# A change to a kernel

A Trainium2 kernel in Tile for eight cores. Each change is traced through the code before it is run; then its result is given, and at the end why.

## The inputs

From the reference program:

~~~python
D_MODEL = 1024
BATCH = 1
SEQ = 2048
DEPTH = 2
N_MIXERS = 2
N_GLA = (DEPTH + 1) // N_MIXERS
N_RWKV = DEPTH // N_MIXERS
GLA_HEADS = 4
GLA_KEY_WIDTH = D_MODEL // 2
GLA_VAL_WIDTH = D_MODEL
GLA_DK = GLA_KEY_WIDTH // GLA_HEADS
GLA_DV = GLA_VAL_WIDTH // GLA_HEADS
GLA_GATE_RANK = 16
GLA_GATE_NORMALIZER = 16.0
GLA_CHUNK = 64
GLA_IN = 2 * GLA_KEY_WIDTH + 2 * GLA_VAL_WIDTH + GLA_GATE_RANK
RWKV_HEAD = 64
RWKV_WIDTH = D_MODEL
RWKV_HEADS = RWKV_WIDTH // RWKV_HEAD
RWKV_DECAY_RANK = 64
RWKV_ICLR_RANK = 64
RWKV_IN = 4 * RWKV_WIDTH + RWKV_DECAY_RANK + RWKV_ICLR_RANK
RMS_EPS = 1e-6
GN_EPS = 64e-5
kernel_name = "hybrid_gla_rwkv7_interleaved"
_first_inputs = setup_float32
_narrow_inputs = setup_float32
~~~

The reference program's inputs, by name, type and shape, before any split over the cores:

~~~text
x: bfloat16 [1, 2048, 1024]
gla_pre_norm: bfloat16 [1, 1024]
gla_w_in: bfloat16 [1, 1024, 3088]
gla_w_alpha_up: bfloat16 [1, 16, 512]
gla_b_alpha: bfloat16 [1, 512]
gla_head_norm: bfloat16 [1, 256]
gla_w_out: bfloat16 [1, 1024, 1024]
gla_post_norm: bfloat16 [1, 1024]
rwkv_pre_norm: bfloat16 [1, 1024]
rwkv_w_in: bfloat16 [1, 1024, 4224]
rwkv_mu: bfloat16 [1, 4224]
rwkv_w0: bfloat16 [1, 1024]
rwkv_w_decay_up: bfloat16 [1, 64, 1024]
rwkv_a0: bfloat16 [1, 1024]
rwkv_w_iclr_up: bfloat16 [1, 64, 1024]
rwkv_k_k: bfloat16 [1, 1024]
rwkv_k_a: bfloat16 [1, 1024]
rwkv_r_k: bfloat16 [1, 16, 64]
rwkv_ln_w: bfloat16 [1, 1024]
rwkv_ln_b: bfloat16 [1, 1024]
rwkv_w_out: bfloat16 [1, 1024, 1024]
rwkv_post_norm: bfloat16 [1, 1024]
~~~

## The kernel

This version passes the check below. Parts that the changes do not touch are left out, as marked.

~~~python
from concourse import mybir
import concourse.bass as bass
from contextlib import nullcontext
from itertools import chain
ACT = mybir.ActivationFunctionType
ALU = mybir.AluOpType
BF = mybir.dt.bfloat16
F32 = mybir.dt.float32
U8 = mybir.dt.uint8
RG8 = [list(range(8))]
SHARD = ("core_a", "core_b", "hbm")
NRING = 9
EM05 = 0.6065306597126334
LN256 = 5.545177444479562
def input_shard_spec():
    return {"x": (None, SHARD, None)}
def kernel(tc, ins, outs):
    nc = tc.nc
    V, S, G, T = nc.vector, nc.scalar, nc.gpsimd, nc.tensor
    pid = nc.partition_id()
    with (
        tc.sbuf_pool(name="cst", bufs=1) as cst,
        tc.sbuf_pool(name="wk", bufs=2) as wk,
        tc.sbuf_pool(name="ring", bufs=NRING) as ring,
        tc.psum_pool(name="pw", bufs=8) as pwk,
    ):
        def ct(name, shape, dt=BF):
            return cst.tile(shape, dt, name=name)
        def pa(dt=F32):
            return pwk.tile([128, 512], F32, name="pwf", tag="pw")
        def pw(dt=F32):
            if dt is BF:
                return pwk.tile([128, 1024], BF, name="pwb", tag="pw")
            return pwk.tile([128, 512], F32, name="pwf", tag="pw")
        def act_set(nm):
            return tc.keep_in_program_order(S.preload_act_table_set(nm))
        gpcm = tc.sbuf_pool(name="gla", bufs=1, reuse_waits="tile")
        gp = gpcm.__enter__()
        xs = gp.tile([128, 2, 1024], BF, name="xs")
        gwd = ins["gla_w_in"][0].rearrange("(k p) c -> p k c", p=128)
        rwd = ins["rwkv_w_in"][0].rearrange("(k p) c -> p k c", p=128)
        gwo_d = ins["gla_w_out"][0].rearrange("(k p) c -> p k c", p=128)
        rwo_d = ins["rwkv_w_out"][0].rearrange("(k p) c -> p k c", p=128)
        order = [("g", gwd, c) for c in (512, 1024, 1536, 0, 2048, 2560)] + [("go", gwo_d, c) for c in (0, 512)]
        order += [("r", rwd, c) for c in (1024, 1536, 0, 2048, 3072, 512, 2560, 3584)] + [("ro", rwo_d, c) for c in (0, 512)]
        wtile = {}
        nxt = [0]
        def prefetch(k):
            for _ in range(k):
                if nxt[0] < len(order):
                    nm, src, c = order[nxt[0]]
                    t = ring.tile([128, 8, 512], BF, name="wg", tag="wg")
                    nc.sync.dma_start(out=t[:], in_=src[:, :, c:c + 512])
                    wtile[nm, c] = t
                    nxt[0] += 1
        def wsl(nm, k, c, n):
            return wtile[nm, c // 512 * 512][:, k, c % 512:c % 512 + n]
        for n in range(2):
            nc.sync.dma_start(out=xs[:, n, :], in_=ins["x"][0, n * 128:(n + 1) * 128, :])
        prow0 = gp.tile([10, 128], BF, name="prow0")
        nc.scalar.dma_start(out=prow0[0:8, :], in_=ins["gla_pre_norm"][0].rearrange("(n p) -> n p", p=128))
        nc.scalar.dma_start(out=prow0[8:10, :], in_=ins["gla_head_norm"][0].rearrange("(n p) -> n p", p=128))
        gad = gp.tile([128, 8, 16], BF, name="gad")
        nc.sync.dma_start(out=gad[:], in_=gwd[:, :, 3072:3088])
        wau = gp.tile([17, 512], BF, name="wau")
        nc.scalar.dma_start(out=wau[0:16, :], in_=ins["gla_w_alpha_up"][0])
        nc.scalar.dma_start(out=wau[16:17, :], in_=ins["gla_b_alpha"][0:1, :])
        prefetch(6)
        prow = gp.tile([89, 128], BF, name="prow")
        off = {"gpre": 0, "hn": 8}
        o = 10
        for nm, src, k in (
            ("gpre2", ins["rwkv_pre_norm"][0], 8), ("mu", ins["rwkv_mu"][0], 33),
            ("a0", ins["rwkv_a0"][0], 8), ("kk", ins["rwkv_k_k"][0], 8), ("ka", ins["rwkv_k_a"][0], 8),
            ("rk", ins["rwkv_r_k"][0].flatten(), 8), ("lnw", ins["rwkv_ln_w"][0], 8), ("lnb", ins["rwkv_ln_b"][0], 8),
        ):
            nc.sync.dma_start(out=prow[o - 10:o - 10 + k, :], in_=src.rearrange("(n p) -> n p", p=128))
            off[nm] = o
            o += k
        prefetch(2)
        gpost = ct("gpost", [128, 1024])
        gpost2 = ct("gpost2", [128, 1024])
        wdu = ct("wdu", [65, 1024])
        wic = ct("wic", [128, 1024])
        rwl = ct("rwl", [128, 8, 128])
        def rstd_of(ss, n, nm, eps=1e-6):
            k = ss.shape[-1]
            l = wk.tile([128, k], F32, name=nm + "l")
            S.activation(out=l[:], in_=ss, func=ACT.Ln, scale=1.0 / n, bias=eps)
            r = wk.tile([128, k], F32, name=nm + "r")
            S.activation(out=r[:], in_=l[:], func=ACT.Exp, scale=-0.5)
            return r
        ident = ct("ident", [128, 128])
        G.memset(ident[:], 1.0)
        G.affine_select(out=ident[:], in_=ident[:], compare_op=ALU.is_equal, fill=0.0, base=0, pattern=[[-1, 128]], channel_multiplier=1)
        pc = ct("pc", [128, 99], F32)
        adT = gp.tile([17, 256], BF, name="adT")
        G.memset(adT[:], 1.0)
        def P(nm, i):
            return pc[:, off[nm] + i:off[nm] + i + 1]
        def gain_evac(dst, ps, nm):
            p8 = ps[:].rearrange("p (d t) -> p d t", d=8)
            V.tensor_tensor(out=dst[:, 0:4, :], in0=p8[:, 0:4, :], in1=pc[:, off[nm]:off[nm] + 4].unsqueeze(2).to_broadcast([128, 4, 128]), op=ALU.mult)
            for d in range(4, 8):
                S.activation(out=dst[:, d, :], in_=p8[:, d, :], func=ACT.Copy, scale=P(nm, d))
        junk = gp.tile([128, 1024], BF, name="junk")
        ss1 = gp.tile([128, 2], F32, name="ss1")
        hh = gp.tile([128, 2, 1024], BF, name="hh")
        hT = gp.tile([128, 8, 256], BF, name="hT")
        act_set("natural_log_exp_and_others")
        V.scalar_tensor_tensor(out=junk[:], in0=xs[:, 0, :], scalar=1.0, in1=xs[:, 0, :], op0=ALU.mult, op1=ALU.mult, accum_out=ss1[:, 0:1])
        S.activation(out=hh[:, 1, :], in_=xs[:, 1, :], func=ACT.Square, accum_out=ss1[:, 1:2])
        rs = rstd_of(ss1[:], 1024, "r1")
        for n in range(2):
            V.tensor_scalar(out=hh[:, n, :], in0=xs[:, n, :], scalar1=rs[:, n:n + 1], scalar2=None, op0=ALU.mult)
        pps = pw(BF)
        T.transpose(pps[0:128, 0:10], prow0[:], ident[0:10, 0:10])
        V.tensor_copy(out=pc[:, 0:10], in_=pps[:, 0:10])
        for n in range(2):
            ps = pw(BF)
            for d in range(8):
                T.transpose(ps[:, d * 128:(d + 1) * 128], hh[:, n, d * 128:(d + 1) * 128], ident[:])
            gain_evac(hT[:, :, n * 128:(n + 1) * 128], ps, "gpre")
        ps = pw()
        for k in range(8):
            T.matmul(ps[0:16, 0:256], lhsT=gad[:, k, :], rhs=hT[:, k, :], start=k == 0, stop=k == 7)
        V.tensor_copy(out=adT[0:16, :], in_=ps[0:16, 0:256])
        gtri = ct("gtri", [128, 3, 128])
        mle = gtri[:, 1, :]
        mgt = gtri[:, 2, :]
        mlt = ct("mlt", [128, 128])
        G.memset(gtri[:], 1.0)
        G.memset(mlt[:], 1.0)
        G.affine_select(out=mle, in_=mle, compare_op=ALU.is_ge, fill=0.0, base=0, pattern=[[1, 128]], channel_multiplier=-1)
        G.affine_select(out=mgt, in_=mgt, compare_op=ALU.is_gt, fill=0.0, base=0, pattern=[[-1, 128]], channel_multiplier=1)
        G.affine_select(out=mlt[:], in_=mlt[:], compare_op=ALU.is_gt, fill=0.0, base=0, pattern=[[1, 128]], channel_multiplier=-1)
        V.tensor_scalar(out=gtri[0:64, 0, :], in0=gtri[0:64, 1, :], scalar1=-1.0, scalar2=None, op0=ALU.add)
        V.tensor_copy(out=gtri[64:128, 0, :], in_=gtri[64:128, 1, :])
        rtri = ct("rtri", [128, 3, 128])
        G.memset(rtri[:], 0.0)
        mask5 = ct("mask5", [128, 320])
        istk = ct("istk", [128, 128])
        G.memset(istk[:], 0.0)
        blk = ct("blk", [128, 128])
        G.memset(blk[:], 0.0)
        selz = ct("selz", [128, 32])
        G.memset(selz[:], 0.0)
        for h in range(2):
            r = slice(64 * h, 64 * h + 64)
            for i, m in enumerate((mle, mlt[:], mgt)):
                V.tensor_copy(out=rtri[r, i, r], in_=m[r, r])
            for i, (m, sg) in enumerate(((mlt[:], -1.0), (mle, 1.0), (mlt[:], -1.0), (mle, 1.0), (mgt, -1.0))):
                V.tensor_scalar(out=mask5[r, 64 * i:64 * i + 64], in0=m[r, r], scalar1=sg, scalar2=None, op0=ALU.mult)
            V.tensor_copy(out=istk[r, 0:64], in_=ident[r, r])
            G.memset(blk[r, r], 1.0)
            G.memset(selz[r, 14 + h:15 + h], 1.0)
        nident = ct("nident", [128, 128])
        V.tensor_scalar(out=nident[:], in0=ident[:], scalar1=-1.0, scalar2=None, op0=ALU.mult)
        cmat = ct("cmat", [128, 128])
        V.scalar_tensor_tensor(out=cmat[:], in0=blk[:], scalar=-1.0 / 64, in1=ident[:], op0=ALU.mult, op1=ALU.add)
        bones = ct("bones", [128, 128])
        V.tensor_scalar(out=bones[:], in0=blk[:], scalar1=0.5, scalar2=None, op0=ALU.mult)
        bsel = ct("bsel", [16, 8, 128])
        G.memset(bsel[:], 1.0)
        G.affine_select(out=bsel[:].rearrange("p j (h f) -> p j h f", h=2), in_=bsel[:].rearrange("p j (h f) -> p j h f", h=2), compare_op=ALU.is_equal, fill=0.0, base=0,
                        pattern=[[-2, 8], [-1, 2], [0, 64]], channel_multiplier=1)
        gmask = gp.tile([128, 4, 128], U8, name="gmask")
        for h in range(4):
            V.tensor_copy(out=gmask[:, h, :], in_=mle)
        lmt = ct("lmt", [128, 8, 8], F32)
        G.memset(lmt[:], 1.0)
        G.affine_select(out=lmt[:], in_=lmt[:], compare_op=ALU.is_ge, fill=0.0, base=-1, pattern=[[1, 8], [-1, 8]], channel_multiplier=0)
        lms = ct("lms", [128, 1, 8], F32)
        V.tensor_copy(out=lms[:], in_=lmt[:, bass.ds(pid, 1), :])
        pen = ct("pen", [128, 1, 8], F32)
        V.tensor_scalar(out=pen[:], in0=lms[:], scalar1=-1.0, scalar2=1e4, op0=ALU.add, op1=ALU.mult)
        atts = [gp.tile([128, 4, 128], BF, name=f"att{n}") for n in range(2)]
        for n in range(2):
            G.memset(atts[n][:], 0.0)
        wdt = ct("wdt", [65, 256])
        G.memset(wdt[:], 1.0)
        hrec = ct("hrec", [128, 9, 8])
        G.memset(hrec[:, 0, :], 0.0)
        G.memset(wic[0:64, :], 0.0)
        def late_params():
            pps = pw(BF)
            T.transpose(pps[0:128, 0:89], prow[:], ident[0:89, 0:89])
            V.tensor_copy(out=pc[:, 10:99], in_=pps[:, 0:89])
            V.tensor_scalar(out=omu, in0=pc[:, off["mu"]:off["mu"] + 33], scalar1=-1.0, scalar2=1.0, op0=ALU.mult, op1=ALU.add)
            V.tensor_scalar(out=oka, in0=pc[:, off["ka"]:off["ka"] + 8], scalar1=-1.0, scalar2=1.0, op0=ALU.mult, op1=ALU.add)
            V.tensor_scalar(out=hlnw, in0=pc[:, off["lnw"]:off["lnw"] + 8], scalar1=0.5, scalar2=None, op0=ALU.mult)
            V.tensor_scalar(out=hlnb, in0=pc[:, off["lnb"]:off["lnb"] + 8], scalar1=0.5, scalar2=None, op0=ALU.mult)
            V.tensor_scalar(out=ha0, in0=pc[:, off["a0"]:off["a0"] + 8], scalar1=0.5, scalar2=None, op0=ALU.mult)
            V.tensor_scalar(out=hhn, in0=pc[:, off["hn"]:off["hn"] + 2], scalar1=0.5, scalar2=None, op0=ALU.mult)
        der = ct("der", [128, 72], F32)
        omu, oka, hlnw, hlnb, hhn, ha0 = der[:, 0:33], der[:, 33:41], der[:, 41:49], der[:, 49:57], der[:, 57:59], der[:, 59:67]
        x1 = ct("x1", [128, 2, 1024], F32)
        h2T = ct("h2T", [128, 8, 257])
        hsnd = ct("hsnd", [128, 8])
        if True:
            kT = gp.tile([128, 4, 256], BF, name="kT")
            qT = gp.tile([128, 4, 256], BF, name="qT")
            def feat_proj(base, dst, sc, h2):
                ps = pa()
                for hq in range(2):
                    h = 2 * h2 + hq
                    for k in range(8):
                        T.matmul(ps[:, hq * 256:(hq + 1) * 256], lhsT=wsl("g", k, base + h * 128, 128), rhs=hT[:, k, :], start=k == 0, stop=k == 7)
                V.tensor_scalar(out=dst[:, 2 * h2:2 * h2 + 2, :], in0=ps[:].rearrange("p (a b) -> p a b", a=2), scalar1=sc, scalar2=None, op0=ALU.mult)
            vt = gp.tile([128, 2, 1024], BF, name="vt")
            def v_proj(n, hf):
                ps = pa()
                for k in range(8):
                    T.matmul(ps[:], lhsT=hT[:, k, n * 128:(n + 1) * 128], rhs=wsl("g", k, 1024 + hf * 512, 512), start=k == 0, stop=k == 7)
                (V.tensor_copy if hf else S.copy)(out=vt[:, n, hf * 512:(hf + 1) * 512], in_=ps[:])
            feat_proj(512, kT, 1.0, 0)
            ls = gp.tile([128, 2, 512], BF, name="ls")
            for n in range(2):
                ps = pw()
                T.matmul(ps[:], lhsT=adT[:, n * 128:(n + 1) * 128], rhs=wau[:], start=True, stop=True)
                az = gp.tile([128, 512], F32, name="az", bufs=2)
                S.activation(out=az[:], in_=ps[:], func=ACT.Abs)
                S.activation(out=az[:], in_=az[:], func=ACT.Exp, scale=-1.0)
                l1 = gp.tile([128, 512], F32, name="l1", bufs=2)
# ... lines 225 to 227 left out
            EQ = gp.tile([128, 4, 256], BF, name="EQ")
            EK = gp.tile([128, 4, 256], BF, name="EK")
            EI = gp.tile([128, 4, 256], BF, name="EI")
            EE = gp.tile([128, 4, 256], BF, name="EE")
            dl = gp.tile([128, 2, 4], F32, name="dl")
            edl = gp.tile([128, 2, 4], F32, name="edl")
            def cums(n, ty):
# ... lines 235 to 242 left out
                elif ty == 1:
                    V.tensor_scalar(out=dl[:, n, :], in0=p4[:, :, 127], scalar1=1.0 / 16, scalar2=None, op0=ALU.mult)
                    S.activation(out=EI[:, :, tsl], in_=p4, func=ACT.Exp, scale=1.0 / 16)
                else:
                    S.activation(out=EE[:, :, tsl], in_=p4, func=ACT.Exp, scale=1.0 / 16)
                    V.tensor_tensor(out=EE[:, :, tsl], in0=kT[:, :, tsl], in1=EE[:, :, tsl], op=ALU.mult)
# ... lines 249 to 254 left out
            dsnd = gp.tile([128, 4], F32, name="dsnd")
            V.tensor_tensor(out=dsnd[:], in0=dl[:, 0, :], in1=dl[:, 1, :], op=ALU.add)
            drcv = gp.tile([128, 8, 4], F32, name="drcv")
            with tc.collective(replica_groups=RG8, shared_outs=[drcv[:]], sems=1) as cc:
                (sem,) = cc.sems
                inc = cc.remote_dma_broadcast_einops(drcv[:], dsnd[:], remote_sem=sem, repeat="R p f -> S p R f")
                cc.wait_inc(sem, inc, acquire=[drcv[:]])
            v_proj(0, 1)
            kendt = gp.tile([128, 2, 512], BF, name="kendt")
            for n in range(2):
                ps = pw(BF)
                for h in range(4):
                    T.transpose(ps[:, h * 128:(h + 1) * 128], EE[:, h, n * 128:(n + 1) * 128], ident[:])
                (V.tensor_copy if n else S.copy)(out=kendt[:, n, :], in_=ps[:, 0:512])
            v_proj(1, 1)
            S0 = gp.tile([128, 4, 256], BF, name="S0")
            snd = gp.tile([128, 1024], BF, name="snd")
            for h2 in range(2):
                for n in range(2):
# ... lines 274 to 277 left out
                    if n == 0:
                        S.copy(out=S0[:, 2 * h2:2 * h2 + 2, :], in_=ps[:].rearrange("p (a b) -> p a b", a=2))
                    else:
                        for hq in range(2):
                            h = 2 * h2 + hq
                            V.scalar_tensor_tensor(out=snd[:, h * 256:(h + 1) * 256], in0=S0[:, h, :], scalar=edl[:, 1, h:h + 1], in1=ps[:, hq * 256:(hq + 1) * 256], op0=ALU.mult, op1=ALU.add)
            rcv = gp.tile([128, 8, 1024], BF, name="rcv")
            with tc.collective(replica_groups=RG8, shared_outs=[rcv[:]], sems=1) as cc:
                (sem,) = cc.sems
                inc = cc.remote_dma_broadcast_einops(rcv[:], snd[:], remote_sem=sem, repeat="R p f -> S p R f")
                cc.wait_inc(sem, inc, acquire=[rcv[:]])
            V.tensor_copy(out=gpost[:, 0:1], in_=snd[:, 1023:1024])
            nc.sync.dma_start(out=gpost[:], in_=ins["gla_post_norm"][0:1, :].to_broadcast([128, 1024]))
            nc.sync.dma_start(out=rwl[:], in_=rwd[:, :, 4096:4224])
            nc.sync.dma_start(out=wdu[0:64, :], in_=ins["rwkv_w_decay_up"][0])
            nc.sync.dma_start(out=wdu[64:65, :], in_=ins["rwkv_w0"][0:1, :])
            nc.sync.dma_start(out=wic[64:128, :], in_=ins["rwkv_w_iclr_up"][0])
            nc.sync.dma_start(out=gpost2[:], in_=ins["rwkv_post_norm"][0:1, :].to_broadcast([128, 1024]))
            prefetch(1)
            feat_proj(0, qT, 128 ** -0.5, 0)
# ... lines 298 to 300 left out
            dlm = gp.tile([128, 4, 16], F32, name="dlm")
            V.memset(dlm[:], 0.0)
            dlm2 = gp.tile([128, 4, 16], F32, name="dlm2")
# ... lines 304 to 309 left out
            dE = gp.tile([128, 4, 8], F32, name="dE")
# ... lines 311 to 317 left out
            sgt = gp.tile([128, 2, 1024], BF, name="sgt")
            act_set("exp_and_others")
            dg = gp.tile([128, 28, 128], BF, name="dg")
            def gate_proj(n, hf):
                ps = pa()
                for k in range(8):
                    T.matmul(ps[:], lhsT=hT[:, k, n * 128:(n + 1) * 128], rhs=wsl("g", k, 2048 + hf * 512, 512), start=k == 0, stop=k == 7)
                th = gp.tile([128, 512], F32, name="az", bufs=2)
                S.activation(out=th[:], in_=ps[:], func=ACT.Tanh, scale=0.5)
                V.scalar_tensor_tensor(out=sgt[:, n, hf * 512:(hf + 1) * 512], in0=th[:], scalar=1.0, in1=ps[:], op0=ALU.add, op1=ALU.mult)
# ... lines 328 to 342 left out
            for n in (1, 0):
                for h2 in range(2):
                    ps = pa()
                    oacc[n, h2] = ps
                    for hq in range(2):
                        h = 2 * h2 + hq
                        T.matmul(ps[:, hq * 256:(hq + 1) * 256], lhsT=atts[n][:, h, :], rhs=vt[:, n, h * 256:(h + 1) * 256], start=hq == 0, stop=False, skip_group_check=True)
            Sin0 = gp.tile([128, 4, 256], BF, name="Sin0")
            Sin1 = gp.tile([128, 4, 256], BF, name="Sin1")
# ... lines 352 to 361 left out
            og = gp.tile([128, 2, 1024], BF, name="og")
            ogT = gp.tile([128, 8, 256], BF, name="ogT")
            sso = gp.tile([128, 2, 4], F32, name="sso")
            ssy = gp.tile([128, 2, 2], F32, name="ssy")
            ssx = gp.tile([128, 2, 2], F32, name="ssx")
            def o_tile(n):
                tsl = slice(n * 128, (n + 1) * 128)
                Sin = Sin1 if n else Sin0
                for h in range(4):
                    ps = oacc[n, h // 2]
                    T.matmul(ps[:, (h % 2) * 256:(h % 2 + 1) * 256], lhsT=EI[:, h, tsl], rhs=Sin[:, h, :], start=False, stop=True, skip_group_check=True)
                for h in range(4):
                    src = oacc[n, h // 2][:, (h % 2) * 256:(h % 2 + 1) * 256]
                    j2 = wk.tile([128, 256], BF, name="j2")
# ... lines 376 to 389 left out
                yield
                yps = [pa(), pa()]
                zt = []
                for hf in range(2):
# ... lines 394 to 396 left out
                    j3 = wk.tile([128, 512], BF, name="j3")
                    S.activation(out=j3[:], in_=yps[hf][:], func=ACT.Square, accum_out=ssy[:, n, hf:hf + 1])
                    z = gp.tile([128, 512], F32, name="l1", bufs=2)
                    V.tensor_tensor(out=z[:], in0=yps[hf][:], in1=gpost[:, fs], op=ALU.mult)
                    zt.append(z)
                sy = wk.tile([128, 1], F32, name="sy")
# ... lines 403 to 409 left out
                sx = wk.tile([128, 1], F32, name="sx")
# ... lines 411 to 419 left out
                if n == 1:
                    V.tensor_copy(out=hsnd[:], in_=h2T[:, :, 256])
                    with tc.collective(replica_groups=RG8, shared_outs=[hrec[:]], sems=1) as cc:
                        (sem,) = cc.sems
                        inc = cc.remote_dma_broadcast_einops(hrec[:, 1:9, :], hsnd[:], remote_sem=sem, repeat="R p f -> S p R f")
                        cc.wait_inc(sem, inc, acquire=[hrec[:]])
            def run(gens, stag):
                live, tick, gens = [], 0, list(gens)
                while gens or live:
                    if gens and tick % stag == 0:
                        live.append(gens.pop(0))
                    for g in list(live):
                        try:
                            next(g)
                        except StopIteration:
                            live.remove(g)
                    tick += 1
            run([o_tile(1), o_tile(0)], 1)
            act_set("exp_and_others")
            prefetch(2)
            V.tensor_copy(out=h2T[:, :, 0:1], in_=hrec[:, bass.ds(pid, 1), :].rearrange("p a b -> p b a"))
        gpcm.__exit__(None, None, None)
        with tc.sbuf_pool(name="rwkv", bufs=1, reuse_waits="tile") as rp:
            def lerp(c, dst, dve=False):
                ps = pa()
                for k in range(8):
                    T.matmul(ps[:, 0:257], lhsT=rwl[:, k, :] if c == 32 else wsl("r", k, c * 128, 128), rhs=h2T[:, k, :], start=k == 0, stop=k == 7)
                t = wk.tile([128, 256], F32, name="lt", bufs=3)
                if dve:
                    V.tensor_scalar(out=t[:], in0=ps[:, 0:256], scalar1=P("mu", c), scalar2=None, op0=ALU.mult)
                else:
                    S.activation(out=t[:], in_=ps[:, 0:256], func=ACT.Copy, scale=P("mu", c))
                V.scalar_tensor_tensor(out=dst, in0=ps[:, 1:257], scalar=omu[:, c:c + 1], in1=t[:], op0=ALU.mult, op1=ALU.add)
            wa = rp.tile([128, 256], BF, name="wa")
            sig = rp.tile([128, 2, 1024], BF, name="sig")
            aT = rp.tile([128, 8, 256], BF, name="aT")
            kr = rp.tile([128, 8, 256], BF, name="kr")
            bonr = rp.tile([128, 8, 128], BF, name="bonr")
            for j in range(8):
                V.tensor_scalar(out=bonr[:, j, :], in0=bones[:], scalar1=P("rk", j), scalar2=None, op0=ALU.mult)
            Bt = rp.tile([128, 8, 256], BF, name="Bt")
            Ct = rp.tile([128, 8, 256], BF, name="Ct")
            RP = rp.tile([128, 8, 4, 64], BF, name="RP")
            Y0 = rp.tile([128, 8, 4, 64], BF, name="Y0")
            snd2 = [rp.tile([128, 4, 128], BF, name=f"snd2{h}") for h in range(2)]
            rcv2 = [None, None]
            def send_states(h):
                rcv2[h] = ring.tile([128, 8, 4, 128], BF, name="rcv2", tag="wg")
                with tc.collective(replica_groups=RG8, shared_outs=[rcv2[h][:]], sems=1) as cc:
                    (sem,) = cc.sems
                    inc = cc.remote_dma_broadcast_einops(rcv2[h][:].rearrange("p r j s -> p r (j s)"), snd2[h][:].rearrange("p j s -> p (j s)"), remote_sem=sem, repeat="R p f -> S p R f")
                    cc.wait_inc(sem, inc, acquire=[rcv2[h][:]])
            def state_prefix(h, ST):
                rc = rcv2[h]
# ... lines 474 to 484 left out
            with tc.sbuf_pool(name="rtmp", bufs=2, reuse_waits="tile") as tp:
                def w(nm, shape, dt=BF, bufs=2):
                    return tp.tile(shape, dt, name=nm, bufs=bufs)
# ... lines 488 to 491 left out
                def head_pair(j):
# ... lines 493 to 497 left out
                    EP = w("EP", [128, 3, 256])
                    EN = w("EN", [128, 256])
# ... lines 500 to 515 left out
                    AR = w("AR", [128, 3, 256], bufs=4)
# ... lines 517 to 530 left out
                    SC = w("SC", [128, 2, 2, 320], bufs=4)
                    PP = w("PP", [128, 4, 192], bufs=4)
# ... lines 533 to 555 left out
                    TK = w("TK", [128, 2, 3, 128], bufs=4)
# ... lines 557 to 565 left out
                    th2 = w("th2", [128, 256])
                    with tc.issue_after(exp_set[0].ins) if j < 2 else nullcontext():
                        S.activation(out=th2[:], in_=gT[:], func=ACT.Tanh, scale=0.5)
                    sg2 = w("sg2", [128, 256])
# ... lines 570 to 575 left out
                    for lv in range(1, 7):
                        if lv == 1:
                            nxtP = PP
                        elif lv < 6:
                            nxtP = w("PP", [128, 4, 192], bufs=4)
                        else:
                            nxtP = w("TT", [128, 4, 64], bufs=2)
                        for n in range(2):
                            ps = pw()
                            for hd in range(2):
                                u = 2 * n + hd
                                for e in range(2):
# ... lines 588 to 591 left out
                                    if lv == 1:
                                        T.matmul(ps[op, b + 64:b + 128], lhsT=Pl[u][op, :], rhs=Pt[u][op, :], start=True, stop=True)
                                    else:
                                        lo = 64 if lv < 5 else 128
                                        T.matmul(ps[op, b + lo:b + 192], lhsT=Pl[u][op, :], rhs=PP[op, u, lo:192], start=True, stop=False, skip_group_check=True)
                                        T.matmul(ps[op, b + 128:b + 192], lhsT=istk[op, 0:64], rhs=PP[op, u, 128:192], start=False, stop=True, skip_group_check=True)
                            p2 = ps[:, 0:384].rearrange("p (a b) -> p a b", a=2)
                            us = slice(2 * n, 2 * n + 2)
                            cp = S.copy if n == 0 or lv % 2 else V.tensor_copy
                            if lv == 1:
                                cp(out=nxtP[:, us, 0:128], in_=p2[:, :, 0:128])
                            elif lv < 5:
                                cp(out=nxtP[:, us, :], in_=p2)
                            elif lv == 5:
                                cp(out=nxtP[:, us, :].rearrange("p a (c b) -> p a c b", c=3)[:, :, 0:3:2, :], in_=p2.rearrange("p a (c b) -> p a c b", c=3)[:, :, 0:3:2, :])
                            else:
                                cp(out=nxtP[:, us, :], in_=p2[:, :, 128:192])
                        if lv == 2:
# ... lines 610 to 617 left out
                        PP = nxtP
# ... lines 619 to 622 left out
                    TT = PP
# ... lines 624 to 626 left out
                            u = 2 * n + hd
                            for e in range(2):
                                op = slice(64 * e, 64 * e + 64)
                                T.matmul(ps[op, u * 128:u * 128 + 128], lhsT=TT[op, u, :], rhs=X0[op, n, hd, :], start=True, stop=True)
                    X = w("X", [128, 4, 128])
                    S.copy(out=X[:], in_=ps[:].rearrange("p (a b) -> p a b", a=4))
                    zh = zhs[j % 2]
                    yield
                    RGt = w("RGt", [128, 4, 2, 64])
                    for e in range(2):
                        ps = pw()
                        kp = slice(64 * e, 64 * e + 64)
                        for n in range(2):
                            for hd in range(2):
                                u = 2 * n + hd
                                op = slice(64 * hd, 64 * hd + 64)
                                hs = slice(64 * hd, 64 * hd + 64)
                                W_, Z_ = X[kp, u, 0:64], X[kp, u, 64:128]
                                b_, v_, k_ = TK[kp, n, 0, hs], TK[kp, n, 1, hs], TK[kp, n, 2, hs]
                                AbT, AkT = SC[kp, n, hd, 64:128], SC[kp, n, hd, 192:256]
                                q = n * 256
                                T.matmul(ps[op, q:q + 64], lhsT=W_, rhs=AbT, start=True, stop=True)
                                T.matmul(ps[op, q + 64:q + 128], lhsT=W_, rhs=b_, start=True, stop=True)
                                T.matmul(ps[op, q + 128:q + 192], lhsT=b_, rhs=Z_, start=True, stop=False)
                                T.matmul(ps[op, q + 128:q + 192], lhsT=k_, rhs=v_, start=False, stop=True)
                                T.matmul(ps[op, q + 192:q + 256], lhsT=Z_, rhs=AbT, start=True, stop=False)
                                T.matmul(ps[op, q + 192:q + 256], lhsT=v_, rhs=AkT, start=False, stop=True)
                        p3 = ps[:].rearrange("p (n s) -> p n s", n=2)
                        V.tensor_tensor(out=RGt[:].rearrange("p (n e) a t -> p n e a t", e=2)[:, :, e, :, :], in0=p3[:, :, 0:128].rearrange("p n (a t) -> p n a t", a=2),
                                        in1=AR[:].rearrange("p a (n e t) -> p n e a t", e=2, n=2)[:, :, e, 1:3, :], op=ALU.add)
                        S.copy(out=zh[:].rearrange("p (n e) s -> p n e s", e=2)[:, :, e, 64:128], in_=p3[:, :, 128:192])
                        S.copy(out=Y0[:, j, :, :].rearrange("p (n e) s -> p n e s", e=2)[:, :, e, :], in_=p3[:, :, 192:256])
                    yield
                    PQ = istk[:]
                    py = pa()
                    for c in range(4):
                        ps = pa()
                        for hd in range(2):
                            op = slice(64 * hd, 64 * hd + 64)
                            if c < 3:
                                T.matmul(ps[op, 0:128], lhsT=RGt[op, c, 1, :], rhs=PQ[op, :], start=True, stop=True)
                            else:
                                T.matmul(ps[op, 0:64], lhsT=PQ[op, 0:64], rhs=RGt[op, c, 1, :], start=True, stop=True)
                                T.matmul(ps[op, 64:128], lhsT=RGt[op, c, 1, :], rhs=PQ[op, 64:128], start=True, stop=True)
                            if c > 0:
                                T.matmul(py[op, (c - 1) * 128:(c - 1) * 128 + 64], lhsT=PQ[op, 0:64], rhs=RGt[op, c, 0, :], start=True, stop=True)
                                T.matmul(py[op, (c - 1) * 128 + 64:c * 128], lhsT=PQ[op, 64:128], rhs=RGt[op, c, 0, :], start=True, stop=True)
                        if c < 3:
                            PQn = w("PQ", [128, 128], bufs=4)
                            dst = PQn[:]
                        else:
                            dst = snd2[j // 4][:, j % 4, :]
                        V.tensor_tensor(out=dst, in0=ps[:, 0:128], in1=zh[:, c, :], op=ALU.add)
                        PQ = dst
                        if c < 3:
                            yield
                    py3 = py[:, 0:384].rearrange("p (c s) -> p c s", c=3)
                    S.copy(out=RP[:, j, 1:4, :], in_=py3[:, :, 0:64])
                    G.tensor_copy(out=RP[:, j, 0, :], in_=RGt[:, 0, 0, :])
                    V.tensor_tensor(out=Y0[:, j, 1:4, :], in0=py3[:, :, 64:128], in1=Y0[:, j, 1:4, :], op=ALU.add)
                    if j % 4 == 3:
                        send_states(j // 4)
                yps = {}
                ygs = {}
                STs = {}
                def half_prefix(h):
                    ST = ring.tile([128, 8, 4, 64], BF, name="ST", tag="wg")
                    yield from state_prefix(h, ST)
                    STs[h] = ST
                def idle(k):
                    for _ in range(k):
                        yield
                def half_y(h):
                    ST = STs[h]
                    if h == 0:
                        act_set("natural_log_exp_and_others")
                    ybuf = ring.tile([128, 16, 256], BF, name="ybuf", tag="wg")
                    yT, yC, yg = ybuf[:, 0:4, :], ybuf[:, 4:8, :], ybuf[:, 8:12, :]
                    ygs[h] = yg
                    sin = ybuf[:, 12:13, :].rearrange("p a (b c) -> p a b c", b=4)
                    V.tensor_copy(out=sin, in_=ST[:, bass.ds(pid, 1), :, :])
                    yield
                    var = pa()
                    for q in range(2):
                        js = slice(4 * h + 2 * q, 4 * h + 2 * q + 2)
                        ys = slice(2 * q, 2 * q + 2)
                        ps = pw()
                        for jj in range(2):
                            j = 2 * q + jj
                            for hd in range(2):
                                op = slice(64 * hd, 64 * hd + 64)
                                T.matmul(ps[op, jj * 256:jj * 256 + 256], lhsT=sin[op, 0, j, :], rhs=RP[op, 4 * h + j, :, :].rearrange("p a b -> p (a b)"), start=True, stop=True)
                        V.tensor_tensor(out=yT[:, ys, :], in0=ps[:].rearrange("p (a b) -> p a b", a=2), in1=Y0[:, js, :, :].rearrange("p a b c -> p a (b c)"), op=ALU.add)
                    yield
                    for q in range(2):
                        ys = slice(2 * q, 2 * q + 2)
                        S.activation(out=yg[:, ys, :], in_=yT[:, ys, :], func=ACT.Square)
                        for jj in range(2):
                            j = 2 * q + jj
                            T.matmul(var[0:16, 0:256], lhsT=selz[:, 14 - 2 * (4 * h + j):30 - 2 * (4 * h + j)], rhs=yg[:, j, :], start=j == 0, stop=j == 3)
                    yield
                    V.tensor_tensor(out=yC[:], in0=yT[:], in1=Ct[:, 4 * h:4 * h + 4, :], op=ALU.mult)
                    vl = rp.tile([16, 256], F32, name="vl")
                    S.activation(out=vl[:], in_=var[0:16, 0:256], func=ACT.Ln, scale=1.0 / 64, bias=64e-5)
                    vr = ybuf[0:16, 13, :]
                    S.activation(out=vr, in_=vl[:], func=ACT.Exp, scale=-0.5)
                    yield
                    for q in range(2):
                        js = slice(4 * h + 2 * q, 4 * h + 2 * q + 2)
                        ys = slice(2 * q, 2 * q + 2)
                        ps = pw()
                        for jj in range(2):
                            T.matmul(ps[:, jj * 256:jj * 256 + 256], lhsT=bsel[:, 4 * h + 2 * q + jj, :], rhs=vr, start=True, stop=True)
                        V.tensor_tensor(out=yC[:, ys, :], in0=ps[:].rearrange("p (a b) -> p a b", a=2), in1=yC[:, ys, :], op=ALU.mult)
                        V.tensor_tensor(out=yg[:, ys, :], in0=yC[:, ys, :], in1=Bt[:, js, :], op=ALU.add)
                        yield
                def out_proj(h):
                    for n in range(2):
                        for hf in range(2):
                            if h == 0:
                                yps[n, hf] = pa()
                            for k in range(4):
                                T.matmul(yps[n, hf][:], lhsT=ygs[h][:, k, n * 128:(n + 1) * 128], rhs=wsl("ro", 4 * h + k, hf * 512, 512), start=h == 0 and k == 0, stop=h == 1 and k == 3)
                                if h == 0 and k % 2:
                                    yield
                lerp(32, wa[:], dve=True)
                S.activation(out=wdt[0:64, :], in_=wa[0:64, :], func=ACT.Tanh)
                n2 = pw()
                def k_lerp(j):
                    lerp(8 + j, kr[:, j, :], dve=j % 2 == 0)
                    ksq = wk.tile([128, 256], BF, name="ksq")
                    S.activation(out=ksq[:], in_=kr[:, j, :], func=ACT.Square, scale=P("kk", j))
                    T.matmul(n2[0:16, 0:256], lhsT=selz[:, 14 - 2 * j:30 - 2 * j], rhs=ksq[:], start=j == 0, stop=j == 7)
                k_lerp(0)
                for hf in range(2):
                    for n in range(2):
                        ps = pw()
                        T.matmul(ps[:], lhsT=wdt[:, n * 128:(n + 1) * 128], rhs=wdu[:, hf * 512:(hf + 1) * 512], start=True, stop=True)
                        th = rp.tile([128, 512], F32, name="sth", bufs=2)
                        S.activation(out=th[:], in_=ps[:], func=ACT.Tanh, scale=0.5)
                        V.tensor_scalar(out=sig[:, n, hf * 512:(hf + 1) * 512], in0=th[:], scalar1=0.5, scalar2=0.5, op0=ALU.mult, op1=ALU.add)
                    k_lerp(1 + hf)
                for j2 in range(4):
                    ps = pw()
                    th = rp.tile([128, 512], F32, name="sth", bufs=2)
                    for jj in range(2):
                        j = 2 * j2 + jj
                        T.matmul(ps[:, jj * 256:jj * 256 + 256], lhsT=wic[:, j * 128:(j + 1) * 128], rhs=wa[:], start=True, stop=True)
                        S.activation(out=th[:, jj * 256:jj * 256 + 256], in_=ps[:, jj * 256:jj * 256 + 256], func=ACT.Tanh, bias=ha0[:, j:j + 1], scale=0.5)
                    V.tensor_scalar(out=aT[:, 2 * j2:2 * j2 + 2, :], in0=th[:].rearrange("p (a b) -> p a b", a=2), scalar1=0.5, scalar2=0.5, op0=ALU.mult, op1=ALU.add)
                    k_lerp(3 + j2)
                act_set("natural_log_exp_and_others")
                k_lerp(7)
                prefetch(2)
                gens = [head_pair(j) for j in range(8)]
                for g in gens[:2]:
                    next(g)
                n2s = rp.tile([16, 256], F32, name="n2s")
                V.tensor_scalar(out=n2s[:], in0=n2[0:16, 0:256], scalar1=1e-24, scalar2=None, op0=ALU.max)
                S.activation(out=n2s[:], in_=n2s[:], func=ACT.Ln, scale=65536.0)
                rnb = rp.tile([16, 256], BF, name="rnb")
                S.activation(out=rnb[:], in_=n2s[:], func=ACT.Exp, scale=-0.5, bias=LN256)
                exp_set = [act_set("exp_and_others")]
                run(gens + [chain(idle(7), half_prefix(0), half_y(0))], 3)
            with tc.sbuf_pool(name="tail", bufs=1, reuse_waits="tile") as up:
                run([half_prefix(1), out_proj(0)], 1)
                run([half_y(1)], 1)
                run([out_proj(1)], 1)
                fin = up.tile([128, 2, 1024], BF, name="fin")
                ss2 = up.tile([128, 2, 2], F32, name="ss2")
                for n in range(2):
                    zt = []
                    for hf in range(2):
                        fs = slice(hf * 512, (hf + 1) * 512)
                        j3 = wk.tile([128, 512], BF, name="j3")
                        S.activation(out=j3[:], in_=yps[n, hf][:], func=ACT.Square, accum_out=ss2[:, n, hf:hf + 1])
                        z = up.tile([128, 512], F32, name="z", bufs=4)
                        V.tensor_tensor(out=z[:], in0=yps[n, hf][:], in1=gpost2[:, fs], op=ALU.mult)
                        zt.append(z)
                    sy = wk.tile([128, 1], F32, name="sy")
                    V.tensor_tensor(out=sy[:], in0=ss2[:, n, 0:1], in1=ss2[:, n, 1:2], op=ALU.add)
                    ry = rstd_of(sy[:], 1024, "ry")
                    for hf in range(2):
                        fs = slice(hf * 512, (hf + 1) * 512)
                        V.scalar_tensor_tensor(out=fin[:, n, fs], in0=zt[hf][:], scalar=ry[:], in1=x1[:, n, fs], op0=ALU.mult, op1=ALU.add)
                    ev = [ring.tile([128, 8, 512], BF, name="ev", tag="wg") for _ in range(2)]
                    with tc.collective(replica_groups=RG8, shared_outs=[ev[0][:], ev[1][:]], sems=1) as cc:
                        (sem,) = cc.sems
                        inc = 0
                        for hf in range(2):
                            inc += cc.remote_dma_broadcast_einops(ev[hf][:], fin[:, n, hf * 512:(hf + 1) * 512], remote_sem=sem, repeat="R p f -> S p R f")
                        cc.wait_inc(sem, inc, acquire=[ev[0][:], ev[1][:]])
                    for hf in range(2):
                        nc.sync.dma_start(out=outs[0][0].rearrange("(r n p) f -> p n r f", n=2, p=128)[:, n, :, hf * 512:(hf + 1) * 512], in_=ev[hf][:])
~~~

## The check

Each version is built for the chip and then run in the instruction-level simulator with its race detector on. The run must end, and the outputs must be finite and agree with the reference within bounds. A version can fail by a data race, a semaphore race, a deadlock, NaN or inf, wrong values, a read of memory that it has not written, or a refusal by the build. The simulator fills memory that was never written with NaN and refuses most reads of bytes that still belong to an earlier tile. Tile gives a tile its slot at its first write; tiles of one tag take their slots in the order in which the code first writes them, while other ready work may be reordered; a deadlock over slots is found when the kernel is built. The race detector takes semaphore waits and drains, with what follows from them, as order. Queue order serves between TensorE's matmuls and transposes, except in the row-tile case below; on another engine it does not order a compute instruction's write after an earlier compute instruction's read, whatever the distance. It also counts as data races, when nothing orders them, two engines on one PSUM bank and 32-partition quadrant, reads included; two matmuls from different row tiles of one tiling mode into one bank and quadrant; and two Pool instructions in which different Q7 cores both read or both write the same 16 partitions, the cores being counted from each operand's start partition. A wait on an engine's compute instruction covers its earlier compute instructions. Most reads of SBUF or PSUM bytes last written under another tensor's name are refused, padding included.

## Change 1, to the kernel above

~~~diff
--- before.py
+++ after.py
@@ -1,5 +1,6 @@
 from concourse import mybir
 import concourse.bass as bass
+from concourse.libnrt import PhysicalAddress, get_dma_mask_from_physical, logical_to_physical_core_id
 from contextlib import nullcontext
 from itertools import chain
 ACT = mybir.ActivationFunctionType
@@ -10,6 +11,7 @@
 RG8 = [list(range(8))]
 SHARD = ("core_a", "core_b", "hbm")
 NRING = 9
+NARM = 512
 EM05 = 0.6065306597126334
 LN256 = 5.545177444479562
 def input_shard_spec():
@@ -809,12 +811,26 @@
                     for hf in range(2):
                         fs = slice(hf * 512, (hf + 1) * 512)
                         V.scalar_tensor_tensor(out=fin[:, n, fs], in0=zt[hf][:], scalar=ry[:], in1=x1[:, n, fs], op0=ALU.mult, op1=ALU.add)
-                    ev = [ring.tile([128, 8, 512], BF, name="ev", tag="wg") for _ in range(2)]
-                    with tc.collective(replica_groups=RG8, shared_outs=[ev[0][:], ev[1][:]], sems=1) as cc:
-                        (sem,) = cc.sems
-                        inc = 0
-                        for hf in range(2):
-                            inc += cc.remote_dma_broadcast_einops(ev[hf][:], fin[:, n, hf * 512:(hf + 1) * 512], remote_sem=sem, repeat="R p f -> S p R f")
-                        cc.wait_inc(sem, inc, acquire=[ev[0][:], ev[1][:]])
+                ev = {(n, hf): ring.tile([128, 8, 512], BF, name="ev", tag="wg") for n in range(2) for hf in range(2)}
+                with tc.collective(replica_groups=RG8, shared_outs=[e[:] for e in ev.values()], sems=2) as cc:
+                    for arm in tc.SwitchCoreId([mybir.EngineType.Pool], n=NARM):
+                        r = arm.logical % 8
+                        node = arm.pa.node_id
+                        dst = logical_to_physical_core_id(arm.logical % 128 - r, node)
+                        if r == 0:
+                            cc.wait_entry_barrier(synchronizes=[ev[0, 0][:]])
+                            inc = 0
+                            for q in range(1, 8):
+                                inc += 2 * bin(get_dma_mask_from_physical(logical_to_physical_core_id(arm.logical % 128 + q, node), dst)).count("1")
+                            for n in range(2):
+                                cc.wait_inc(cc.sems[n], inc, acquire=[ev[n, 0][:], ev[n, 1][:]])
+                        else:
+                            pa0 = PhysicalAddress.from_phys(dst, node_id=node)
+                            for n in range(2):
+                                for hf in range(2):
+                                    cc.remote_dma(ev[n, hf][:, r, :], fin[:, n, hf * 512:(hf + 1) * 512], remote_sem=cc.sems[n], pid=pa0.pnc, routing_id=pa0.rid,
+                                                  dma_engine_mask=get_dma_mask_from_physical(arm.pa.phys, dst))
+                for n in range(2):
+                    nc.scalar.dma_start(out=outs[0][0, n * 128:(n + 1) * 128, :], in_=fin[:, n, :])
                     for hf in range(2):
-                        nc.sync.dma_start(out=outs[0][0].rearrange("(r n p) f -> p n r f", n=2, p=128)[:, n, :, hf * 512:(hf + 1) * 512], in_=ev[hf][:])
+                        nc.sync.dma_start(out=outs[0][0].rearrange("(r n p) f -> p n r f", n=2, p=128)[:, n, 1:8, hf * 512:(hf + 1) * 512], in_=ev[n, hf][:, 1:8, :])
~~~

### Trace

1. The diff, hunk by hunk.
   - Imports: `PhysicalAddress`, `get_dma_mask_from_physical`, `logical_to_physical_core_id`.
   - `NARM = 512`, the number of arms of a switch on the core id.
   - The `ev` tiles: four of `[128, 8, 512]` BF, tag `wg` of `ring`, first used after both trips of the `n` loop. Previously two were made per trip.
   - The collective: one with two semaphores and four shared outputs, in place of two with one semaphore each. `remote_dma_broadcast_einops` is replaced by a switch on Pool: the arm with `r == 0` waits, and the arms with `r` from 1 to 7 each send four pieces to rank 0.
   - The output: a new `nc.scalar.dma_start` of `fin` into rows 0 to 255, and the sync stores narrowed to ranks 1 to 7.

2. Arms and addresses. For logical 0, `r = 0` and `dst` is core 0. For logical 3, `r = 3` and `dst` is physical of 3 - 3 = 0. For logical 7, `dst` is again that of core 0. For logical 131, `131 % 128 - 3 = 0` on that arm's node. Each group of eight therefore sends to its first core, and 512 arms match four nodes of sixteen chips of eight cores, the hierarchy that the Trainium skill gives in its overview. The targets are consistent.

3. Is the root's count right? Each sender makes, per `n`, two DMAs (`hf` 0 and 1) on `cc.sems[n]`. The root adds `2 * bin(mask).count("1")` for q = 1 to 7, with the mask computed from the same pair of source and `dst` that the sender uses. If one engine of the mask posts one increment, the totals agree: a sender whose mask has m engines gives 2 × m per semaphore, and the root adds these up over its seven senders. The Trainium skill's DMA page describes each participating engine posting +1 after its data; for this remote form, with its explicit mask, it does not state the increment. Nothing printed contradicts the count, and the separate semaphore per `n` keeps the increments of the two halves apart.

4. Can a sender strike the root's slots early? The root calls `cc.wait_entry_barrier(synchronizes=[ev[0, 0][:]])`, naming one tile of the four. All four are listed in `shared_outs`. Whether the senders' ready wait covers all four rests on the builder and is not visible here. This remains an open doubt, not a finding.

5. Ring slots. The weights take 6 + 2 + 8 + 2 = 18 tiles of tag `wg`; `rcv2`, `ST` and `ybuf` add two each, making 24. The four `ev` tiles are the 25th to 28th. Their size is 8 × 512 × 2 = 8192 bytes per partition, the size of the others. With nine slots, the tiles still held could include the two `ro` tiles and the late `rcv2`, `ST` and `ybuf`, but all are read for the last time in `out_proj(1)` or before. That run precedes `fin`. The four slots come free, so there is no slot cycle.

6. `fin` as a source. `V.scalar_tensor_tensor(out=fin[:, n, fs], ...)` writes every byte of `fin[128, 2, 1024]` on each core: n = 0, halves 0 and 1; n = 1, halves 0 and 1. The remote DMAs and the scalar DMA only read it. The shapes `ev[n, hf][:, r, :]` and `fin[:, n, hf*512:(hf+1)*512]` are both 128 × 512. The scalar store writes rows `n*128` to `n*128+127`, which for the root is rank 0's share. No overlap with the narrowed sync store arises, since that starts at rank 1, row 256.

7. Who writes `ev` before it is read? On the root, rank r's sender writes `ev[n, hf][:, r, :]` for r = 1 to 7 and the root reads `[:, 1:8, :]`. Index 0 is never written and is no longer read. On the root this closes through `cc.wait_inc(cc.sems[n], inc, acquire=[ev[n, 0][:], ev[n, 1][:]])`.

8. The same question on core 3. Its arm takes the `else` branch: it sends `fin` to `pa0`, core 0, four times. No arm on any core sends to core 3, since `dst` always has `r` subtracted. In the old code `repeat="R p f -> S p R f"` delivered every rank's piece to every core. Now nothing at all writes `ev` on core 3.

9. Does core 3 nevertheless read it? The statement `nc.sync.dma_start(out=outs[0][0].rearrange(...)[:, n, 1:8, ...], in_=ev[n, hf][:, 1:8, :])` stands after the switch, at the level of the `n` loop, outside the test `if r == 0`. All eight cores run it, for n = 0 and 1 and hf = 0 and 1. On core 3 the source is 128 × 7 × 512 elements in a ring slot whose bytes were last written as something else: by count, one of the earlier `wg` tiles such as a weight slab, `rcv2`, `ST` or `ybuf`. The rule of the check is that most reads of SBUF or PSUM bytes last written under another tensor's name are refused. The listing in `shared_outs` tells Tile that the collective writes them, so no build-time objection need follow, but no DMA puts bytes there.

10. The rest on core 3. Were that read let through, its output would hold stale ring bytes for rows 256 to 2047, and its scalar store would put rank 3's `fin` in rows 0 to 255, which belong to rank 0. If the outputs of cores 1 to 7 are compared, their values are wrong; if only the first core's output counts, those rows do not matter. The read comes before any comparison.

11. Waiting. Cores 1 to 7 have no `wait_inc` in their arms, so their sync stores wait for no arriving data and can be issued as soon as Tile lets them through. No wait there lacks an increment, and the root's wait has its seven senders. A hang is not indicated by the printed lines.

12. Weighing. The fault certain on every schedule is the unguarded load of `ev[n, hf][:, 1:8, :]` on the seven cores that receive nothing. The doubts over the barrier naming one tile and over the increments per engine are only possible faults. What could spare the version is a check that follows rank 0 alone, or a collective that hands over `shared_outs` as written. The forecast is a refusal of a read of bytes still belonging to an earlier ring tile.

Verdict before the run: it reads memory that it has not written, or goes out of bounds (chance of passing: 24 in 100).

### Result

The version read memory that it had not written, or went out of bounds.

~~~text
concourse.bass_interp.WorkerFailure: Worker process crashed during simulation: 2 (exit code 1), 3 (exit code 1), 7 (exit code 1), 8 (exit code 1)
Worker 2 raised RuntimeError: Attempt to read data for sbuf tensor ev_4668 (id: 470) accessed memory that's potentially conflicting with
- wg_897 (line 54, id: 131)
(The other workers' errors are in this exception's `raised`, and on stderr.)
~~~

## Why change 1 failed

Another version passed the same check. Against the failing version:

~~~diff
--- before.py
+++ after.py
@@ -830,7 +830,8 @@
                                 for hf in range(2):
                                     cc.remote_dma(ev[n, hf][:, r, :], fin[:, n, hf * 512:(hf + 1) * 512], remote_sem=cc.sems[n], pid=pa0.pnc, routing_id=pa0.rid,
                                                   dma_engine_mask=get_dma_mask_from_physical(arm.pa.phys, dst))
-                for n in range(2):
-                    nc.scalar.dma_start(out=outs[0][0, n * 128:(n + 1) * 128, :], in_=fin[:, n, :])
-                    for hf in range(2):
-                        nc.sync.dma_start(out=outs[0][0].rearrange("(r n p) f -> p n r f", n=2, p=128)[:, n, 1:8, hf * 512:(hf + 1) * 512], in_=ev[n, hf][:, 1:8, :])
+                with tc.If(pid == 0):
+                    for n in range(2):
+                        nc.sync.dma_start(out=outs[0][0, n * 128:(n + 1) * 128, :], in_=fin[:, n, :])
+                        for hf in range(2):
+                            nc.sync.dma_start(out=outs[0][0].rearrange("(r n p) f -> p n r f", n=2, p=128)[:, n, 1:8, hf * 512:(hf + 1) * 512], in_=ev[n, hf][:, 1:8, :])
~~~

In change 1 only the arms with `r` from 1 to 7 send, and their `dst` is always the group's first core. `cc.remote_dma(ev[n, hf][:, r, :], ...)` therefore writes `ev` on rank 0 alone, where before `repeat="R p f -> S p R f"` filled it on every core.

The stores with `in_=ev[n, hf][:, 1:8, :]` stand after the switch, so all eight cores run them. Here the `wait_inc` declares a count, and the join pads the other arms up to the root's, so on the seven senders the stores are released with nothing landed. They read a ring slot of tag `wg` last written as a weight slab. The message names that pair, `ev_4668` against `wg_897`, on worker 2; the same pattern on the other crashed workers is likely. The deciding rule, stated in the check, is that most reads of SBUF or PSUM bytes last written under another tensor's name are refused.

`with tc.If(pid == 0):` removes the read on the seven cores that receive nothing: a cure, not a silenced check. The change from `nc.scalar` to `nc.sync` for the `fin` store is incidental.

A chip would store stale ring bytes, weights in the slot that the message names, into those cores' rows 256 to 2047 (not run); whether anyone uses these cores' outputs is not printed, so the harm is unclear.

The trace in hindsight. The forecast was right. Steps 8 and 9 decided it: nothing writes `ev` on a sender, and the store outside `if r == 0` reads it there. One detail of step 5 is false: the `ST` tiles, `[128, 8, 4, 64]` in BF, take 8 × 4 × 64 × 2 = 4096 bytes per partition, not the 8192 of the other ring tiles; a slot is sized to the largest tile of its tag, so the step's conclusion stands. Recounted: 6 + 2 + 8 + 2 = 18 weight tiles, 24 with `rcv2`, `ST` and `ybuf`, and `ev` as the 25th to 28th; 4 × 16 × 8 = 512 arms. Step 11 left out that the join pads the senders' count, which is why those stores are released rather than hang. The doubts of steps 3 and 4, the increments per mask and the barrier naming one tile, stand unchanged in the passing version, so they do not fail in the simulator; that settles nothing about a chip. Step 10's second fault, other ranks' `fin` in rows 0 to 255, is absent there.

To carry over. When a broadcast to all cores becomes a gather to one, check that every later read of the receive buffer runs only on the core that receives; a wait inside one switch arm does not fill the buffer on the others.
